# A change to a kernel

A Trainium2 kernel in raw Bass. Each change is traced through the code before it is run; then its result is given, and at the end why.

## The inputs

From the reference program:

~~~python
D_MODEL = 1024
BATCH = 1
SEQ = 1024
DEPTH = 2
HEAD_DIM = 64
A_HEADS = D_MODEL // 4 // HEAD_DIM
A_WIDTH = A_HEADS * HEAD_DIM
B_HEADS = D_MODEL // 2 // (2 * HEAD_DIM)
B_QK = B_HEADS * 2 * HEAD_DIM
B_V = B_HEADS * 2 * HEAD_DIM
C_WIDTH = D_MODEL // 4
MIX_WIDTH = A_WIDTH + B_V + C_WIDTH
IN_COLS = 3 * A_WIDTH + 2 * B_QK + B_V + 3 * C_WIDTH
SPLITS = (A_WIDTH, 2 * A_WIDTH, 3 * A_WIDTH,
          3 * A_WIDTH + B_QK, 3 * A_WIDTH + 2 * B_QK, 3 * A_WIDTH + 2 * B_QK + B_V,
          3 * A_WIDTH + 2 * B_QK + B_V + C_WIDTH, 3 * A_WIDTH + 2 * B_QK + B_V + 2 * C_WIDTH)
DILATED_PATTERNS = ((128, 1), (512, 4), (2048, 16))
Q_BLOCK = 128
CONV_WIDTH = 3
D_FF = ((8 * D_MODEL // 3 + 127) // 128) * 128
ROPE_THETA = 500000.0
ROPE_FRACTION = 4
NORM_EPS = 1e-6
SUBLN_EPS = 1e-5
kernel_name = "hybrid_dilated_diffattn_shortconv_block"
_drawn_inputs = setup_inputs
def setup_inputs(seed: int = 0) -> dict:
    key = jax.random.key(seed)
    ks = jax.random.split(key, 16)
    def nrm(k, shape, scale):
        return jax.random.normal(k, shape, jnp.float32) * scale
    return {
        "x": nrm(ks[0], (BATCH, SEQ, D_MODEL), 1.0),
        "positions": jnp.tile(jnp.arange(SEQ, dtype=jnp.int32)[None, :], (BATCH, 1)),
        "norm_mix_g": 1.0 + nrm(ks[1], (DEPTH, D_MODEL), 0.05),
        "w_in": nrm(ks[2], (DEPTH, D_MODEL, IN_COLS), D_MODEL ** -0.5),
        "lambda_q1": nrm(ks[3], (DEPTH, HEAD_DIM), 0.1),
        "lambda_k1": nrm(ks[4], (DEPTH, HEAD_DIM), 0.1),
        "lambda_q2": nrm(ks[5], (DEPTH, HEAD_DIM), 0.1),
        "lambda_k2": nrm(ks[6], (DEPTH, HEAD_DIM), 0.1),
        "subln_g": 1.0 + nrm(ks[7], (DEPTH, 2 * HEAD_DIM), 0.05),
        "conv_mix_w": nrm(ks[8], (DEPTH, CONV_WIDTH, C_WIDTH), CONV_WIDTH ** -0.5),
        "w_out": nrm(ks[9], (DEPTH, MIX_WIDTH, D_MODEL), MIX_WIDTH ** -0.5),
        "norm_ffn_g": 1.0 + nrm(ks[10], (DEPTH, D_MODEL), 0.05),
        "w_up": nrm(ks[11], (DEPTH, D_MODEL, 2 * D_FF), D_MODEL ** -0.5),
        "conv_ffn_w": nrm(ks[12], (DEPTH, CONV_WIDTH, D_FF), CONV_WIDTH ** -0.5),
        "w_down": nrm(ks[13], (DEPTH, D_FF, D_MODEL), D_FF ** -0.5),
        "final_g": 1.0 + nrm(ks[14], (D_MODEL,), 0.05),
    }
def setup_inputs(seed=0):
    import zlib
    import numpy as np
    out = dict(_drawn_inputs(seed))
    spreads = {}
    factors = {}
    for name, (base, spread) in spreads.items():
        noise = np.random.default_rng([zlib.crc32(name.encode()), seed]).standard_normal(out[name].shape)
        drawn = base * np.exp(spread * noise) if base else spread * noise
        out[name] = __import__('jax').numpy.asarray(drawn.astype(out[name].dtype))
    for name, factor in factors.items():
        out[name] = (out[name] * factor).astype(out[name].dtype)
    return out
~~~

## The kernel

This version passes the check below. Parts that the changes do not touch are left out, as marked.

~~~python
import math
from contextlib import ExitStack
import numpy as np
import concourse.bass as bass
import concourse.mybir as mybir
P = 128
D_MODEL = 1024
SEQ = 1024
DEPTH = 2
HEAD_DIM = 64
A_UNITS = D_MODEL // 4 // P
B_UNITS = D_MODEL // 2 // P
# ... lines 13 to 16 left out
QB = SEQ // P
HALF = 512
# ... lines 19 to 25 left out
NORM_EPS, SUBLN_EPS = 1e-6, 1e-5
# ... lines 27 to 29 left out
ATTENDING = A_UNITS + B_UNITS
# ... lines 31 to 85 left out
FINAL = ATTENDING - 1
# ... lines 87 to 96 left out
SPLIT_BY_POOL = (0, 1, 2, 3, C0)
PENULTIMATE = FINAL - 1
MIX_ORDER = SPLIT_BY_POOL + (C1, PENULTIMATE)
# ... lines 100 to 116 left out
    for layer in range(DEPTH):
# ... lines 118 to 156 left out
def build(nc, x_t, positions, stream, vectors, first_g, rope, identity, causal, dilation, out_t):
# ... lines 158 to 164 left out
    with ctx:
        def sbuf(name, shape, dtype=f32):
            return ctx.enter_context(nc.sbuf_tensor(name, shape, dtype))
        def sem(name):
            return ctx.enter_context(nc.semaphore(name))
        def shared(*tensors):
            with ExitStack() as scope:
                return [scope.enter_context(nc.sbuf_tensor(*tensor)) for tensor in tensors]
# ... lines 173 to 201 left out
        head_sums = sbuf("head_sums", [P, 2, QB])
        factor = sbuf("factor", [P, 2])
        rs = sbuf("rs", [P, 3, QB])
        ps = ctx.enter_context(nc.psum_tensor("ps", [P, 8, HALF], f32))
# ... lines 206 to 227 left out
        def bank(b, n=1):
            return ps[:, b:b + n, :].rearrange("p b t -> p (b t)")
        PROJ, SCORE, TURNED, HEAD = 0, 2, 6, 7
        DOWN = SCORE + 2
        SPARE = SCORE + 2
        IDLE = (SCORE + 1, SCORE + 3)
# ... lines 234 to 238 left out
        OPEN_BANKS = {OPENED[0]: (PROJ, PROJ + 1), OPENED[1]: (SCORE, SCORE + 2)}
# ... lines 240 to 243 left out
        def turning_step(u):
            return 1 if u == FINAL else 0
        def heads_of(u):
            return final_heads if u == FINAL else heads
# ... lines 248 to 261 left out
        dve_seq, act_seq = sem("dve_seq"), sem("act_seq")
# ... lines 263 to 284 left out
        roots_ready = sem("roots_ready")
        heads_ready, heads_turned, mix_kept = sem("heads_ready"), sem("heads_turned"), sem("mix_kept")
        conv_done = sem("conv_done")
        mix_by_pool, mix_hi_done, mix_lo_done = sem("mix_by_pool"), sem("mix_hi_done"), sem("mix_lo_done")
# ... lines 289 to 337 left out
        def _(sp):
            last_in = {}
            def load(n):
# ... lines 341 to 349 left out
                elif kind == NARROW:
                    wide = P * len(EARLY)
                    sp.dma_start(place[:, 0:wide], stream[base + out_rows_tile(FINAL), :, 0:wide])\
# ... lines 353 to 366 left out
            def load_h(layer):
                for n, m in enumerate(MIX_ORDER + (FINAL,)):
                    if m in SPLIT_BY_POOL:
                        sp.wait_ge(mix_by_pool, layer * len(SPLIT_BY_POOL) + n + 1)
# ... lines 371 to 434 left out
        def _(pool):
# ... lines 436 to 567 left out
            def split_mix(layer, m):
# ... lines 569 to 575 left out
                pool.tensor_tensor(lo, h[:, m, :], hi.bitcast(f32), ALU.subtract).then_inc(mix_by_pool, 1)
# ... lines 577 to 582 left out
            for layer in range(DEPTH):
# ... lines 584 to 589 left out
                split_mix(layer, SPLIT_BY_POOL[0])
                pool.wait_ge(half_done, layer * LAYER_HALVES + PROJECTED)
                for m in SPLIT_BY_POOL[1:]:
# ... lines 593 to 609 left out
        def _(pe):
# ... lines 611 to 626 left out
            def take_bank(b):
                if b in held:
                    pe.wait_ge(evac_done, held[b] + 1)
            def half_ends(b, instruction):
                instruction.then_inc(half_done, 1)
                held[b] = half[0]
                half[0] += 1
# ... lines 634 to 637 left out
            def project_half(n, t, b, between={}):
                s = ready(n)
                take_bank(b)
# ... lines 641 to 645 left out
                half_ends(b, ended)
            def out_rows(n, t, b, units, start, stop, between={}):
                s = slot_of(n)
                for u in units:
                    if u in between:
                        between[u]()
                    hi, lo = mixed[u]
                    ended = three_pass(bank(b), s, slice(u * P, (u + 1) * P), hi[:, halves_of_t[t]],
                                       lo[:, halves_of_t[t]], start and u == units[0], stop and u == units[-1])
                return ended
# ... lines 656 to 678 left out
            def first_products(layer):
# ... lines 680 to 682 left out
                for i, (a, x, b) in enumerate(PLAIN):
                    pe.wait_ge(block_ready, blocks[a] + 1)
                    if i < 2:
                        take_bank(b)
# ... lines 687 to 778 left out
            def sum_squares(t):
                pe.wait_ge(partial_ready, seen(partial_ready))
                for b in range(QB // 2):
                    block_of_t = slice(t * HALF + b * P, t * HALF + (b + 1) * P)
                    ended = pe.matmul(ps[:, NORM[t], b:b + 1], squares[0][0][:, block_of_t], ones[:, 0:1],
                                      start=True, stop=True)
                ended.then_inc(sum_done, 1)
            def sum_end(t):
                pe.wait_ge(pairs_ready, DEPTH + t + 1)
                pe.wait_ge(squares_ready[t], KT * (2 * DEPTH + 1))
                for b in range(QB // 2):
                    block_of_t = slice(t * HALF + b * P, t * HALF + (b + 1) * P)
                    for m in (0, SUMMED):
                        ended = pe.matmul(ps[:, NORM[t], b:b + 1], squares[0][m][:, block_of_t], ones[:, 0:1],
                                          start=m == 0, stop=m == SUMMED)
                ended.then_inc(sum_done, 1)
            def sum_first_rows(layer):
# ... lines 796 to 798 left out
                for b in range(QB // 2):
                    for row in rows:
                        ended = pe.matmul(ps[:, NORM[1], b:b + 1], row[:, HALF + b * P:HALF + (b + 1) * P], ones[:, 0:1],
                                          start=row is rows[0], stop=row is rows[-1])
                ended.then_inc(sum_done, 1)
            def sum_last_row(layer):
# ... lines 805 to 807 left out
                for b in range(QB // 2):
                    ended = pe.matmul(ps[:, NORM[1], b:b + 1], row[:, HALF + b * P:HALF + (b + 1) * P], ones[:, 0:1],
# ... lines 810 to 815 left out
            def start_normed(order, fed=None):
                tiles = (next_tile(), next_tile())
                banks = (PROJ, SPARE)
                def heads_of_x(i, t):
                    s, b = ready(tiles[i]), banks[i] + t
                    take_bank(b)
# ... lines 822 to 831 left out
                def rests_of_x(i, t):
# ... lines 833 to 838 left out
                    half_ends(banks[i] + t, ended)
# ... lines 840 to 857 left out
                    project_half(n, 0, THIRD[0], {3: lambda: spread(0), 6: lambda: sum_squares(1)})
                pe.wait_ge(lam_exped, 1)
                project_half(n, 1, THIRD[1], {3 if fed is not None else 1: lambda: spread(1)})
            def scores(g, i):
                keys, queries = (i + 1) * P, slice(i * P, (i + 1) * P)
                for j in (1, 0):
                    if g:
                        pe.wait_ge(top_done, 2 * (g - 1) + 2 - j)
                    for n in range(0, keys, HALF):
                        wide = min(HALF, keys - n)
                        out = ps[:, SCORE + 2 * j + n // HALF, 0:wide]
                        pe.matmul(out, q_split[:, j, queries], k_twice[:, j, n:n + wide], start=True, stop=False)
                        ended = pe.matmul(out, q_split[:, j, queries], k_lo[:, j, n:n + wide], start=False, stop=True)
                    ended.then_inc(score_done, 1)
            def turn_group(g, i, dilated, layer, u, n):
                j, b0, blocks = groups(i, dilated)[n]
                if dilated:
                    pe.wait_ge(exp_done, 2 * g + 2 - j)
                else:
                    pe.wait_ge(prob_ready, plain_steps(layer, u, i))
                if turned[0]:
                    pe.wait_ge(turned_out, turned[0])
                for b in range(blocks):
                    ended = pe.transpose(ps[:, TURNED, b * P:(b + 1) * P], prob[:, g % 2, j, (b0 + b) * P:(b0 + b + 1) * P],
                                         eye[:, :])
                ended.then_inc(turned_done, 1)
                turned[0] += 1
            def attend_group(g, i, dilated, layer, u, n):
                j, b0, blocks = groups(i, dilated)[n]
                count = group_count(layer, u, i) + n
                pe.wait_ge(turned_out, count + 1)
                at = j * HEAD_DIM if dilated else 0
                dims = slice(HEAD_DIM * j, HEAD_DIM * (j + 1)) if dilated else slice(0, P)
                wide = dims.stop - dims.start
                for b in range(b0, b0 + blocks):
                    ended = pe.matmul(ps[:, HEAD, at:at + wide], turned_groups[count % 2][:, (b - b0) * P:(b - b0 + 1) * P],
                                      v_cur[:, b, dims], start=b == 0, stop=b == i)
                return ended
            def turn_v():
                for b in range(QB):
                    ended = pe.transpose(ps[:, IDLE[b // 4], (b % 4) * P:(b % 4 + 1) * P],
                                         v_next[:, b * P:(b + 1) * P], eye[:, :])
                ended.then_inc(v_turned, 1)
            def turn_heads(layer, u):
                if u < A_UNITS:
                    pe.wait_ge(head_out, 2 * (step_of(layer, u, QB - 1) + 1))
                else:
                    pe.wait_ge(heads_ready, layer * B_UNITS + u - A_UNITS + 1)
                for b in range(QB):
                    ended = pe.transpose(ps[:, IDLE[b // 4], (b % 4) * P:(b % 4 + 1) * P],
                                         heads_of(u)[:, b, :], eye[:, :])
                ended.then_inc(heads_turned, 1)
            def attention(layer):
                first_half = layer * LAYER_HALVES
                def first_scores():
                    pe.wait_ge(eye_in, 16)
                    pe.wait_ge(zeros_ready, 2 * (layer + 1))
                    pe.wait_ge(first_ready, layer + 1)
                    pe.wait_ge(first_hi_kept, 4 * (layer + 1))
                    scores(step_of(layer, 0, 0), 0)
                n = next_tile()
                project_half(n, 0, PROJ)
                project_half(n, 1, PROJ + 1, {KT // 2: first_scores})
                left = None
                for u in range(ATTENDING):
                    dilated = u < A_UNITS
                    for i in range(QB):
                        g, todo = step_of(layer, u, i), groups(i, dilated)
                        if i == 3 and u == 0:
                            pe.wait_ge(cur_ready, layer * ATTENDING + 1)
                            pe.wait_ge(hi_kept, 4 * (layer * ATTENDING + 1))
                        if i == 3 and u < FINAL:
                            pe.wait_ge(mix_kept, 2 * (layer * PENULTIMATE + u))
                        elif i == 3:
                            pe.wait_ge(penultimate_lo, 2 * (layer + 1))
                        if i < QB - 1:
                            scores(g + 1, i + 1)
                        if left is not None:
                            attend_group(*left).then_inc(head_done, 1)
                            left = None
# ... lines 938 to 949 stand in the diff
                            turn_v()
                        if u < FINAL:
                            if i % 2 == 0:
                                n = next_tile()
                            project_half(n, i % 2, PROJ + i % 2)
# ... lines 955 to 965 stand in the diff
                                n = next_tile()
                                ready(n)
                            take_bank(PROJ + t)
                            if i < QB - 1:
# ... lines 970 to 975 stand in the diff
                            turn_heads(layer, u - 1)
                        if i == QB - 1 and u < FINAL:
                            pe.wait_ge(cur_ready, layer * ATTENDING + u + 2)
                            pe.wait_ge(hi_kept, 4 * (layer * ATTENDING + u + 2))
                            scores(g + 1, 0)
                        if g:
                            pe.wait_ge(head_out, 2 * g)
                        for m in range(len(todo)):
                            if m + 1 < len(todo):
                                turn_group(g, i, dilated, layer, u, m + 1)
                            if m and m + 1 == len(todo) and i < QB - 1:
                                left = (g, i, dilated, layer, u, m)
                            else:
                                ended = attend_group(g, i, dilated, layer, u, m)
                        if left is None:
                            ended.then_inc(head_done, 1)
            def out_projection(layer):
                opened = [tile[0] - 1] + [next_tile() for _ in OPENED[1:]]
                for n, m in zip(opened, OPENED):
                    ready(n)
                    for t, b in enumerate(OPEN_BANKS[m]):
                        if m == OPENED[0] and t == 0:
                            continue
                        if m == OPENED[0]:
                            take_bank(b)
                        else:
                            pe.wait_ge(top_done, 2 * (step_of(layer, FINAL, QB - 1) + 1))
                        out_rows(n, t, b, MIX_ORDER, True, False)
                    if m == OPENED[0]:
                        turn_heads(layer, FINAL)
                pe.wait_ge(final_lo, 2 * (layer + 1))
                for n, m in zip(opened, OPENED):
                    for t, b in enumerate(OPEN_BANKS[m]):
                        half_ends(b, out_rows(n, t, b, (FINAL,), False, True))
                banks = [b for m in OPENED for b in OPEN_BANKS[m]]
                s = ready(next_tile())
                for n, m in enumerate(EARLY):
                    for t in range(2):
                        b = banks[(2 * n + t) % 4]
                        take_bank(b)
                        half_ends(b, three_pass(bank(b), s, slice(m * P, (m + 1) * P), x_hi[:, FINAL, halves_of_t[t]],
                                                x_lo[:, FINAL, halves_of_t[t]], True, True))
                between = {(7, 1): {4: lambda: sum_squares(0)}, (6, 1): {2: lambda: spread(0)},
                           (5, 1): {5: lambda: sum_first_rows(layer)}}
                late = {}
                for m in LATE:
                    late[m, 0] = late[m, 1] = next_tile()
                late[LATE[0], 1] = next_tile()
                for i, (m, t) in enumerate(LATE_ORDER):
                    b = PROJ + i % 2
                    ready(late[m, t])
                    take_bank(b)
                    half_ends(b, out_rows(late[m, t], t, b, tuple(range(MIX_UNITS)), True, True, between.get((m, t), {})))
            pe.wait_ge(lam_ready, seen(lam_ready))
            pe.matmul(ps[:, HEAD, 0:2 * DEPTH], ones[:, :], lam[:, :], start=True, stop=True).then_inc(lam_summed, 1)
            for layer in range(DEPTH):
                start_normed(tuple(range(KT)), layer - 1 if layer else None)
                attention(layer)
                out_projection(layer)
                for what, n in feed_forward():
                    if what == "up":
                        if n > 1:
                            products(layer, n)
                        elif n:
                            second_products(layer)
                        else:
                            first_products(layer)
                    elif n < PAIRS - 1:
                        down(layer, n)
                    else:
                        last_down(layer)
        @block.scalar
        def _(act):
            seen = Seen()
            turned, block_at = [0], [0]
            def head_tile(m, t, by):
                act.activation(x_hi[:, m, halves_of_t[t]], h[:, m, halves_of_t[t]], ACT.Copy, scale=by)\
                   .then_inc(x_hi_ready, 1)
            def square_tile(out, m, t):
                act.activation(out, h[:, m, halves_of_t[t]], ACT.Square).then_inc(squares_ready[t], 1)
# ... lines 1056 to 1146 left out
            def keep_turned(g, i, dilated, n):
                size = groups(i, dilated)[n][2] * P
                act.wait_ge(turned_done, turned[0] + 1)
                act.activation(turned_groups[turned[0] % 2][:, 0:size], ps[:, TURNED, 0:size], ACT.Copy)\
                   .then_inc(turned_out, 1)
                turned[0] += 1
            def keep_v():
                act.wait_ge(v_turned, seen(v_turned))
                flat = v_cur[:, :, :].rearrange("p b d -> p (b d)")
                for t in range(2):
                    act.activation(flat[:, halves_of_t[t]], bank(IDLE[t]), ACT.Copy).then_inc(v_kept, 1)
            def keep_mix(layer, u):
                act.wait_ge(heads_turned, seen(heads_turned))
                by = 1.0 if u < A_UNITS else gain_of(layer, V_SUBLN_SCALED, 0)
                if u >= PENULTIMATE:
                    for t in range(2):
                        act.activation(x_hi[:, u, halves_of_t[t]], bank(IDLE[t]), ACT.Copy, scale=by)\
                           .then_inc(final_hi if u == FINAL else penultimate_hi, 1)
                else:
                    if layer:
                        act.wait_ge(h_saved[u], 16 * layer)
                    for t in range(2):
                        act.activation(h[:, u, halves_of_t[t]], bank(IDLE[t]), ACT.Copy, scale=by)\
# ... lines 1170 to 1194 left out
            def keep_head(g, i, u):
# ... lines 1196 to 1198 left out
                if dilated:
                    for j in range(2):
                        act.activation(heads[:, i, HEAD_DIM * j:HEAD_DIM * (j + 1)],
                                       ps[:, HEAD, HEAD_DIM * j:HEAD_DIM * (j + 1)], ACT.Copy,
                                       scale=share[:, g % 2, j:j + 1]).then_inc(head_out, 1)
                else:
                    act.activation(heads[:, i, :], ps[:, HEAD, 0:P], ACT.Copy, scale=share[:, g % 2, 0:1])\
                       .then_inc(head_out, 1)
                    act.activation(ps[:, HEAD, P:2 * P], ps[:, HEAD, 0:P], ACT.Square,
                                   scale=share[:, g % 2, 0:1], accum_out=head_sums[:, u // FINAL, i:i + 1]).then_inc(head_out, 1)
            def scale_heads(layer):
                heads = heads_of(PENULTIMATE)
                act.wait_ge(roots_ready, layer + 1)
                for b in range(QB):
                    act.activation(heads[:, b, :], heads[:, b, :], ACT.Copy, scale=rs[:, 2, b:b + 1]).then_inc(act_seq, 1)
                act.wait_ge(act_seq, seen(act_seq, QB))
                act.sem_inc(heads_ready, 1)
            def split_second_channel(layer):
                act.wait_ge(half_done, layer * LAYER_HALVES + PROJECTED)
                act.wait_ge(conv_done, (layer + 1) * C_UNITS)
                act.activation(x_hi[:, C1, :], h[:, C1, :], ACT.Copy).then_inc(mix_hi_done, 1)
            def attention(layer):
# ... lines 1221 to 1223 left out
                for u in range(ATTENDING):
                    dilated = u < A_UNITS
                    for i in range(QB):
# ... lines 1227 to 1235 left out
                        if u < FINAL and i == QB - 2:
                            keep_q(attended + u + 1)
                        if u < FINAL and i == QB - 1:
# ... lines 1239 to 1241 left out
                        if u == FINAL and i == 0:
                            split_second_channel(layer)
                            scale_heads(layer)
                        for n in range(1, many):
                            keep_turned(g, i, dilated, n)
                            if u < FINAL and i == QB - 1 and n == max(1, many - 2):
                                exps(g + 1, 0)
                        keep_head(g, i, u)
                keep_mix(layer, FINAL)
# ... lines 1251 to 1312 left out
            act.activation(lam_exp[:, :], ps[:, HEAD, 0:2 * DEPTH], ACT.Exp).then_inc(lam_exped, 1)
# ... lines 1314 to 1336 left out
        def _(dve):
# ... lines 1338 to 1366 left out
            def rsqrt(sums, width, eps, room, others=None):
                mean, t, y = room
                if others is None:
                    dve.tensor_scalar(mean, sums, 1.0 / width, eps, ALU.mult, ALU.add).then_inc(dve_seq, 1)
                else:
                    dve.scalar_tensor_tensor(mean, sums, 1.0 / width, others, ALU.mult, ALU.add).then_inc(dve_seq, 1)
                dve.wait_ge(dve_seq, seen(dve_seq))
                dve.tensor_scalar(y.bitcast(i32), mean.bitcast(i32), 1, None, ALU.arith_shift_right)\
                   .then_inc(dve_seq, 1)
                dve.wait_ge(dve_seq, seen(dve_seq))
                dve.tensor_scalar(y.bitcast(i32), y.bitcast(i32), -1.0, float(0x5F3759DF), ALU.mult, ALU.add)\
                   .then_inc(dve_seq, 1)
                dve.wait_ge(dve_seq, seen(dve_seq))
                for _ in range(3):
                    dve.scalar_tensor_tensor(t, y, -0.5, mean, ALU.mult, ALU.mult).then_inc(dve_seq, 1)
                    dve.wait_ge(dve_seq, seen(dve_seq))
                    dve.tensor_tensor(t, t, y, ALU.mult).then_inc(dve_seq, 1)
                    dve.wait_ge(dve_seq, seen(dve_seq))
                    dve.scalar_tensor_tensor(y, t, 1.5, y, ALU.add, ALU.mult).then_inc(dve_seq, 1)
                    dve.wait_ge(dve_seq, seen(dve_seq))
                return y
# ... lines 1388 to 1394 left out
                    added = dve.tensor_tensor(rows[0][:, part], other, rows[0][:, part], ALU.add)
                    if m < KT - 1:
                        added.then_inc(dve_seq, 1)
                        dve.wait_ge(dve_seq, seen(dve_seq))
                added.then_inc(partial_ready, 1)
            def first_sums():
                n = QB // 2
                dve.wait_ge(sum_done, seen(sum_done))
                dve.tensor_scalar(rs[:, 2, 0:n], ps[:, NORM[1], 0:n], 1.0 / D_MODEL, NORM_EPS, ALU.mult, ALU.add)\
                   .then_inc(sums_read, 1)
                dve.wait_ge(sums_read, seen(sums_read))
                return rs[:, 2, 0:n]
            def roots(t, others=None):
                dve.wait_ge(sum_done, seen(sum_done))
                n = QB // 2
                room = (rs[:, 0, 0:n], rs[:, 1, 0:n], ps[:, NORM[t], P:P + n])
                y = rsqrt(ps[:, NORM[t], 0:n], D_MODEL, NORM_EPS, room, others)
                blocks = [P, QB // 2, P]
                dve.tensor_tensor(diagonal[:, halves_of_t[t]].rearrange("p (b q) -> p b q", q=P),
                                  eye[:, :].unsqueeze(1).broadcast_to(blocks), y.unsqueeze(2).broadcast_to(blocks),
                                  ALU.mult).then_inc(diag_ready, 1)
            def rotate(x, part=slice(0, SEQ), done=next_ready):
                swap = [p ^ (ROPE_DIMS // 2) for p in range(32)]
                dve.wait_ge(evac_done, half[0])
                dve.stream_shuffle(shuffled[:, part], x[:, part], swap).then_inc(dve_seq, 1)
                dve.wait_ge(dve_seq, seen(dve_seq))
                dve.tensor_tensor(shuffled[:, part], shuffled[:, part], sin_t[:, part], ALU.mult).then_inc(dve_seq, 1)
                dve.tensor_tensor(x[:, part], x[:, part], cos_t[:, part], ALU.mult).then_inc(dve_seq, 1)
                dve.wait_ge(dve_seq, seen(dve_seq, 2))
                dve.tensor_tensor(x[:, part], x[:, part], shuffled[:, part], ALU.add).then_inc(done, 1)
            def keep_k(attended, part=slice(0, SEQ), rotated=None):
                if rotated is None:
                    dve.wait_ge(next_ready, 2 * attended + 2)
                else:
                    dve.wait_ge(first_rotated, rotated)
                if attended % ATTENDING:
                    dve.wait_ge(score_done, 2 * attended * QB)
                dve.tensor_copy(k_twice[low, 0, part], k_next[low, part]).then_inc(dve_seq, 1)
                dve.tensor_copy(k_twice[high, 1, part], k_next[high, part]).then_inc(dve_seq, 1)
            def keep_rests(attended, part=slice(0, SEQ), heads_kept=None, done=cur_ready):
                if heads_kept is None:
                    dve.wait_ge(hi_kept, 4 * attended + 2)
                else:
                    dve.wait_ge(first_hi_kept, heads_kept)
                dve.tensor_tensor(q_split[high, 0, part], q_next[low, part], q_split[low, 0, part].bitcast(f32),
                                  ALU.subtract).then_inc(dve_seq, 1)
                dve.tensor_tensor(q_split[low, 1, part], q_next[high, part], q_split[high, 1, part].bitcast(f32),
                                  ALU.subtract).then_inc(dve_seq, 1)
                dve.wait_ge(dve_seq, seen(dve_seq, 4))
                dve.tensor_tensor(k_lo[low, 0, part], k_next[low, part], k_twice[low, 0, part].bitcast(f32),
                                  ALU.subtract).then_inc(dve_seq, 1)
                dve.tensor_tensor(k_lo[high, 1, part], k_next[high, part], k_twice[high, 1, part].bitcast(f32),
                                  ALU.subtract).then_inc(dve_seq, 1)
                dve.wait_ge(dve_seq, seen(dve_seq, 2))
                dve.sem_inc(done, 1)
            def tops(layer, u, i):
                g, keys, dilated = step_of(layer, u, i), (i + 1) * P, u < A_UNITS
                mask = dilated_mask if dilated else causal_mask
                if g >= 2:
                    before = (layer, u, i - 1) if i else (layer, u - 1, QB - 1) if u else (layer - 1, FINAL, QB - 1)
                    dve.wait_ge(turned_done, group_count(*before))
                for j in (1, 0):
                    dve.wait_ge(score_done, 2 * g + 2 - j)
                    dve.tensor_tensor_reduce(out=prob[:, g % 2, j, 0:keys], in0=bank(SCORE + 2 * j, 2)[:, 0:keys],
                                             in1=mask[:, SEQ - keys:SEQ], scale=-SCALE,
                                             scalar=3e38, op0=ALU.add, op1=ALU.min,
                                             accum_out=neg_top[:, g % 2, j:j + 1]).then_inc(top_done, 1)
            def shares(layer, u, i):
                g, at = step_of(layer, u, i), step_of(layer, u, i) % 2
                dve.wait_ge(exp_done, 2 * g + 2)
                dve.reciprocal(share[:, at, :], total[:, at, :]).then_inc(share_ready, 1)
                if u < A_UNITS:
                    return
                dve.wait_ge(share_ready, g + 1)
                keys = (i + 1) * P
                p0, p1 = prob[:, at, 0, 0:keys], prob[:, at, 1, 0:keys]
                dve.scalar_tensor_tensor(factor[:, at:at + 1], share[:, at, 1:2], gain_of(layer, V_NEG_LAM, 0),
                                         total[:, at, 0:1], ALU.mult, ALU.mult).then_inc(dve_seq, 1)
                dve.wait_ge(dve_seq, seen(dve_seq))
                dve.scalar_tensor_tensor(p0, p1, factor[:, at:at + 1], p0, ALU.mult, ALU.add).then_inc(prob_ready, 1)
# ... lines 1475 to 1481 stand in the diff
                y = rsqrt(head_sums[:, u // FINAL, :], P, SUBLN_EPS, [rs[:, n, :] for n in range(3)])
                for b in range(QB):
                    dve.tensor_scalar(heads[:, b, :], heads[:, b, :], y[:, b:b + 1], None, ALU.mult)\
                       .then_inc(dve_seq, 1)
                dve.wait_ge(dve_seq, seen(dve_seq, QB))
                dve.sem_inc(heads_ready, 1)
            def gate(channel):
                dve.wait_ge(evac_done, half[0])
                dve.tensor_tensor(gated_x, h[:, channel, :], gated_x, ALU.mult).then_inc(dve_seq, 1)
                dve.wait_ge(dve_seq, seen(dve_seq))
            def convolve(layer, channel):
                out, taps = h[:, channel, :], V_CONV_MIX + TAPS * (channel - C0)
                dve.tensor_scalar(out, gated_x, gain_of(layer, taps, 2), None, ALU.mult).then_inc(dve_seq, 1)
                dve.wait_ge(dve_seq, seen(dve_seq))
                for back in (1, 2):
                    dve.scalar_tensor_tensor(out[:, back:], gated_x[:, 0:SEQ - back], gain_of(layer, taps, 2 - back),
                                             out[:, back:], ALU.mult, ALU.add).then_inc(dve_seq, 1)
                    dve.wait_ge(dve_seq, seen(dve_seq))
            def gate_out(channel):
                dve.wait_ge(evac_done, half[0])
                dve.tensor_tensor(h[:, channel, :], gated_b, h[:, channel, :], ALU.mult).then_inc(conv_done, 1)
            def split_second_channel():
                dve.wait_ge(mix_hi_done, seen(mix_hi_done))
                dve.tensor_tensor(x_lo[:, C1, :], h[:, C1, :], x_hi[:, C1, :].bitcast(f32), ALU.subtract)\
                   .then_inc(mix_lo_done, 1)
            def rest_of_turned(layer, u, rounded, rested):
                dve.wait_ge(rounded, 2 * (layer + 1))
                for t in range(2):
                    dve.scalar_tensor_tensor(x_lo[:, u, halves_of_t[t]], bank(IDLE[t]),
                                             gain_of(layer, V_SUBLN_SCALED, 0),
                                             x_hi[:, u, halves_of_t[t]].bitcast(f32), ALU.mult, ALU.subtract)\
                       .then_inc(rested, 1)
            def evacuate_projection(layer, u, i):
                unit, group = DURING[u][i // 2]
                if unit < ATTENDING:
                    out = (q_next[:, :], k_next[:, :], v_next[:, :])[group]
                    if group == K and i % 2 == 0:
                        dve.wait_ge(hi_kept, 4 * (layer * ATTENDING + u + 1))
                    if group == V and i % 2 == 0:
                        dve.wait_ge(v_turned, layer * ATTENDING + u + 1)
                else:
                    out = (gated_b, h[:, unit, :], gated_x)[group]
                    if layer and group == GATED_C:
                        dve.wait_ge(h_saved[unit], 16 * layer)
                    if layer and group == GATED_H:
                        dve.wait_ge(h_saved[4], 16 * layer)
                evacuate(i % 2, out, PROJ + i % 2)
            def attention(layer):
                attended = layer * ATTENDING
                first, second = halves_of_t
                evacuate(0, q_next[:, :], PROJ)
                evacuate(0, k_next[:, :], SPARE)
                roots(1)
                if layer:
                    dve.wait_ge(h_saved[5], 16 * layer)
                    dve.wait_ge(tables_back, 32 * layer)
                else:
                    dve.wait_ge(tables_in, 16 * 4)
                rotate(q_next, first, first_rotated)
                dve.wait_ge(first_rotated, 2 * layer + 1)
                rotate(k_next, first, first_rotated)
                keep_k(attended, first, 2 * layer + 2)
                dve.wait_ge(rstd_ready, seen(rstd_ready))
                evacuate(1, q_next[:, :], PROJ + 1)
                evacuate(1, k_next[:, :], SPARE + 1)
                keep_rests(attended, first, 4 * layer + 2, first_ready)
                for t in range(2):
                    evacuate(t, v_next[:, :], THIRD[t])
                dve.wait_ge(first_hi_kept, 4 * layer + 2)
                evacuate(0, q_next[:, :], PROJ)
                dve.wait_ge(masks_in, 32 * (layer + 1))
                tops(layer, 0, 0)
                rotate(q_next, second)
                shares(layer, 0, 0)
                for u in range(ATTENDING):
                    for i in range(QB):
                        if i < QB - 1:
                            tops(layer, u, i + 1)
                            if i == 0 and u > A_UNITS:
                                norm_heads(layer, u - 1)
# ... lines 1562 to 1567 stand in the diff
                            keep_rests(attended, second)
                            evacuate(1, q_next[:, :], PROJ + 1)
                            if layer == 0:
                                lambdas()
                        if u < FINAL and i == QB - 2:
                            keep_k(attended + u + 1)
                            keep_rests(attended + u + 1)
                        if u < FINAL:
                            evacuate_projection(layer, u, i)
                        elif i == 2:
                            for t in range(2):
                                add_out(layer, EARLY[0], t, PROJ + t)
                        elif 2 < i < QB - 1:
                            add_out(layer, EARLY[(i - 1) // 2], (i + 1) % 2, PROJ + (i + 1) % 2)
                        if u < FINAL and i == 1:
                            rotate(q_next)
                        if u < FINAL and i == 3:
                            rotate(k_next)
                        if u == 1 and i == 0:
                            convolve(layer, C0)
                        if u == 0 and i == QB - 1:
                            gate(C0)
                        if u == 1 and i == QB - 1:
                            gate_out(C0)
                        if u == 3 and i == QB - 1:
                            gate(C1)
                        if u == 4 and i == 0:
# ... lines 1595 to 1602 stand in the diff
                            tops(layer, u + 1, 0)
                            shares(layer, u + 1, 0)
                norm_heads(layer, FINAL)
            def out_projection(layer):
                rest_of_turned(layer, FINAL, final_hi, final_lo)
                banks = [b for m in OPENED for b in OPEN_BANKS[m]]
                for n, m in enumerate(OPENED):
                    for t in range(2):
                        add_out(layer, m, t, banks[2 * n + t])
                for n, m in enumerate(EARLY):
                    for t in range(2):
                        add_out(layer, m, t, banks[(2 * n + t) % 4])
                for n, (m, t) in enumerate(LATE_ORDER[:3]):
                    add_out(layer, m, t, PROJ + n % 2)
            def first_blocks(layer):
                norm, rows = 2 * layer + 1, range(KT // 2)
                def take(x, k):
                    m, t = {"B11": (k, 0), "B21": (KT // 2 + k, 0), "B12": (k, 1), "B22": (KT // 2 + k, 1)}[x]
                    if x == "B22":
                        dve.wait_ge(b21_kept, layer * KT // 2 + k + 1)
                    dve.scalar_tensor_tensor(raw(x, k), h[:, m, halves_of_t[t]], gain_of(layer, V_FFN_G, m),
                                             bank(NORM[t]), ALU.mult, ALU.mult).then_inc(xn_ready, 1)
                def form(x, k, ahead, other, op):
                    dve.wait_ge(b_lo_ready, rested(layer, ahead, k))
                    dve.wait_ge(xn_ready, made(layer, other, k))
                    by = kept_b21[:, k, :] if other == "B21" else raw(other, k)
                    dve.tensor_tensor(raw(x, k), raw(ahead, k), by, op).then_inc(xn_ready, 1)
                def rest(x, k):
                    dve.wait_ge(b_hi_ready, rounded(layer, x, k))
                    hi, lo = x_blocks[x]
                    dve.tensor_tensor(lo[:, k, :], raw(x, k), hi[:, k, :].bitcast(f32), ALU.subtract)\
                       .then_inc(b_lo_ready, 1)
                def add_late(n):
                    add_out(layer, *LATE_ORDER[n], PROJ + n % 2)
                partial(norm, 0, SUMMED_FFN)
                roots(0)
                add_late(3)
                dve.wait_ge(squares_ready[1], KT * norm + SUMMED_FFN + 1)
                dve.tensor_tensor(squares[1][0][:, HALF:], bank(LAST_SQUARES[1]), squares[1][0][:, HALF:], ALU.add)\
                   .then_inc(partial_ready, 1)
                dve.wait_ge(spread_done, 2 * norm + 1)
                for k in rows:
                    take("B11", k)
                for k in rows:
                    rest("B11", k)
                add_late(4)
                for k in rows:
                    take("B21", k)
                rest("B21", 0)
                rest("B21", 1)
                others = first_sums()
                add_late(5)
                rest("B21", 2)
                rest("B21", 3)
                roots(1, others)
                dve.wait_ge(b_lo_ready, rested(layer, "B21", rows[-1]))
                dve.wait_ge(spread_done, 2 * norm + 2)
                take("B22", 0)
                for x, after in (("B22", "B12"), ("B12", None)):
                    for k in rows[1:]:
                        take(x, k)
                        rest(x, k - 1)
                    if after:
                        take(after, 0)
                        rest(x, rows[-1])
                form("T3", 0, "B22", "B12", ALU.subtract)
                rest("B12", rows[-1])
                for x, ahead, other, op in (("T3", "B22", "B12", ALU.subtract), ("T2", "T3", "B11", ALU.add)):
                    for k in rows[1:]:
                        form(x, k, ahead, other, op)
                        rest(x, k - 1)
                    if x == "T3":
                        form("T2", 0, "T3", "B11", ALU.add)
                    rest(x, rows[-1])
                convolve_gates(layer, 0)
                dve.sem_inc(conv_ready, 1)
                for k in rows:
                    form("T4", k, "T2", "B21", ALU.subtract)
                dve.wait_ge(first_out, 4 * (layer + 1))
                dve.sem_inc(combined, PRODUCTS)
# ... lines 1683 to 1885 left out
    for layer in range(DEPTH):
# ... lines 1887 to 1913 left out
    for layer in range(DEPTH):
# ... lines 1915 to 1947 left out
~~~

## The check

Each version is built for the chip and then run in the instruction-level simulator with its race detector on. The run must end, and the outputs must be finite and agree with the reference within bounds. A version can fail by a data race, a semaphore race, a deadlock, NaN or inf, wrong values, a read of memory that it has not written, or a refusal by the build. The simulator fills memory that was never written with NaN and refuses most reads of bytes that still belong to an earlier tile.

## Change 1, to the kernel above

~~~diff
--- before.py
+++ after.py
@@ -938,12 +938,15 @@
                         if u == FINAL and i == 0:
                             n = next_tile()
                             ready(n)
-                            take_bank(PROJ)
                             pe.wait_ge(mix_by_pool, layer * len(SPLIT_BY_POOL) + 1)
-                            out_rows(n, 0, PROJ, MIX_ORDER[:1], True, False)
+                            for t in range(2):
+                                take_bank(PROJ + t)
+                                out_rows(n, t, PROJ + t, MIX_ORDER[:1], True, False)
                         if u == FINAL and i == 1:
-                            pe.wait_ge(mix_by_pool, layer * len(SPLIT_BY_POOL) + 3)
-                            out_rows(n, 0, PROJ, MIX_ORDER[1:3], False, False)
+                            for m in (2, 3):
+                                pe.wait_ge(mix_by_pool, layer * len(SPLIT_BY_POOL) + m + 1)
+                                for t in range(2):
+                                    out_rows(n, t, PROJ + t, MIX_ORDER[m:m + 1], False, False)
                         turn_group(g, i, dilated, layer, u, 0)
                         if i == 0:
                             pe.wait_ge(evac_done, first_half + PROJECTED_V[u])
@@ -955,11 +958,10 @@
                         elif i == 2:
                             pe.wait_ge(mix_by_pool, len(SPLIT_BY_POOL) * (layer + 1))
                             pe.wait_ge(mix_lo_done, layer + 1)
-                            out_rows(n, 0, PROJ, MIX_ORDER[3:-1], False, False)
+                            out_rows(n, 0, PROJ, MIX_ORDER[4:-1], False, False)
                             pe.wait_ge(penultimate_lo, 2 * (layer + 1))
                             half_ends(PROJ, out_rows(n, 0, PROJ, MIX_ORDER[-1:], False, True))
-                            take_bank(PROJ + 1)
-                            half_ends(PROJ + 1, out_rows(n, 1, PROJ + 1, MIX_ORDER, True, True))
+                            half_ends(PROJ + 1, out_rows(n, 1, PROJ + 1, MIX_ORDER[4:], False, True))
                         elif i > 2:
                             t = (i + 1) % 2
                             if t == 0:
@@ -970,6 +972,10 @@
                                 half_ends(PROJ + t, out_rows(n, t, PROJ + t, MIX_ORDER, True, True))
                             else:
                                 out_rows(n, t, PROJ + t, MIX_ORDER, True, False)
+                        if u == FINAL and i == 0:
+                            pe.wait_ge(mix_by_pool, layer * len(SPLIT_BY_POOL) + 2)
+                            for t in range(2):
+                                out_rows(n, t, PROJ + t, MIX_ORDER[1:2], False, False)
                         if i == 0:
                             pe.wait_ge(v_kept, 2 * (layer * ATTENDING + u + 1))
                         if u and i == turning_step(u):
@@ -1475,7 +1481,7 @@
             def norm_heads(layer, u):
                 dve.wait_ge(head_out, 2 * (step_of(layer, u, QB - 1) + 1))
                 if u == PENULTIMATE:
-                    in_bank = rsqrt(head_sums[:, u // FINAL, :], P, SUBLN_EPS, (rs[:, 0, :], rs[:, 1, :], ps[:, PROJ + 1, 0:QB]))
+                    in_bank = rsqrt(head_sums[:, u // FINAL, :], P, SUBLN_EPS, (rs[:, 0, :], rs[:, 1, :], ps[:, IDLE[0], 0:QB]))
                     dve.tensor_copy(rs[:, 2, :], in_bank).then_inc(roots_ready, 1)
                     return
                 heads = heads_of(u)
@@ -1562,6 +1568,8 @@
                             if u == 0 and i == 0:
                                 dve.wait_ge(next_ready, 2 * attended + 1)
                                 rotate(k_next, second)
+                            if u == FINAL and i == 1:
+                                split_second_channel()
                             shares(layer, u, i + 1)
                         if u == 0 and i == 0:
                             keep_k(attended, second)
@@ -1595,8 +1603,6 @@
                             convolve(layer, C1)
                         if u == 4 and i == 5:
                             gate_out(C1)
-                        if u == FINAL and i == 0:
-                            split_second_channel()
                         if u == FINAL and i == 1:
                             rest_of_turned(layer, PENULTIMATE, penultimate_hi, penultimate_lo)
                         if u < FINAL and i == QB - 1:
~~~

### Trace

1. Hunks in order.
- PE, u == FINAL, i == 0: `take_bank` and the first `out_rows` now cover PROJ and PROJ + 1 (banks 0 and 1), unit MIX_ORDER[0].
- PE, i == 1: units MIX_ORDER[2] and [3] go into both banks, with `mix_by_pool` waits of base + 3 and base + 4.
- PE, i == 2: bank 0 takes MIX_ORDER[4:-1] and then the last unit. Bank 1 takes MIX_ORDER[4:] with start False, and its `take_bank` is gone.
- PE, i == 0, later in the step: MIX_ORDER[1] into both banks after `mix_by_pool` base + 2.
- DVE `norm_heads(PENULTIMATE)`: the third rsqrt room moves from `ps[:, PROJ + 1, 0:QB]` to `ps[:, IDLE[0], 0:QB]`.
- DVE: `split_second_channel()` moves from the end of FINAL i == 0 to between `tops(FINAL, 2)` and `shares(FINAL, 2)` at i == 1.

2. Numbers. D_MODEL // 4 // 128 = 2, so A_UNITS = 2, B_UNITS = 4, ATTENDING = 6, FINAL = 5, PENULTIMATE = 4. With C0 and C1 as the two channel units after them (6 and 7; their definitions are left out), MIX_ORDER = (0, 1, 2, 3, 6, 7, 4). Banks: PROJ 0, SCORE 2, TURNED 6, HEAD 7, IDLE = (3, 5). Scores of j = 0 use bank 2, and bank 3 once keys exceed 512; j = 1 uses banks 4 and 5.

3. Does each accumulation still cover each unit once? Bank 0: unit 0 (start), then 1, then 2, 3, then 6, 7, then 4 (stop). Bank 1: 0 (start), 1, 2, 3, then 6, 7, 4 (stop). Each is seven units. In `out_rows`, start applies only where `start and u == units[0]`, so the later calls accumulate. TensorE completes matmuls in program order, and other matmuls between these calls name other banks, so no foreign `first_mm` clears bits in banks 0 or 1. The sums are complete.

4. Is bank 1 free when its first unit arrives at i == 0? `take_bank(PROJ + 1)` waits for `held[1] + 1`, the evacuation of the half projected at u = 4, i = 7. DVE issues it in `evacuate_projection(layer, 4, 7)`, before FINAL starts. The old rsqrt scratch in bank 1 would have met this matmul, and it has moved away. Dropping the `take_bank` at i == 2 leaves nothing unguarded, since the bank has been owned since i == 0.

5. Are the units split before they are read? The pool splits in order 0, 1, 2, 3, 6, and each split increments `mix_by_pool` on its last subtraction. PE waits base + 1 for unit 0, + 2 for unit 1, + 3 and + 4 for units 2 and 3, and + 5 before unit 6. Unit 7 needs `mix_lo_done`, waited at i == 2. Unit 4 needs `penultimate_lo`, waited before bank 0's last unit and therefore before bank 1's on the same queue. Part of `split_mix` is left out, but each count names the right member.

6. Could the new PE waits stall for ever? The pool's printed gate is `half_done` at PROJECTED. Its value is not printed, though the old code also waited on these splits inside FINAL, at + 1 and then + 3. The new + 2 wait at i == 0 follows `turn_v`, and the fourth split needs unit 3, whose heads are turned during u = 4. No printed line makes a split depend on PE work of FINAL.

7. Can the moved DVE split deadlock? It waits `mix_hi_done`, which ACT raises at FINAL i == 0 after `half_done` PROJECTED and `conv_done`. DVE completes `gate_out(C1)` at u = 4, i = 5. DVE reaches the new place after `tops(FINAL, 2)`, whose scores PE issues at i == 1, before the i == 2 wait on `mix_lo_done`. The increment comes from work that does not need i == 2 of PE. This closes.

8. Is the moved scratch legal? In rsqrt, mean is `rs[:, 0, :]`, t is `rs[:, 1, :]` and y is in PSUM. `scalar_tensor_tensor(y, t, 1.5, y, ...)` has one PSUM input, and the writes are 4-byte. At most one tensor input comes from PSUM in every step, so the operands are fine. The width 0:8 is inside bank 3.

9. Who else uses bank 3 while y lives there? DVE reaches the scratch at u = 5, i = 0: `tops(layer, FINAL, 1)`, then `norm_heads(layer, 4)`, which waits `head_out` for step (4, 7). It then writes bank 3, columns 0 to 7, eleven times over (two seed operations, then three Newton rounds). Correction: y is written by the shift, the subtraction from the constant and one operation per Newton round, five writes in all, with reads between them and a last read in `dve.tensor_copy(rs[:, 2, :], in_bank)`.

10. The old reader of bank 3, `tops(4, 7)` with 1024 keys, ran earlier on DVE and is covered by the `head_out` wait for step (4, 7), and PE's scores into it were complete before that. The past side closes. Scores for (5, 0) and (5, 1) need 128 and 256 keys, so they stay in banks 2 and 4.

11. What does PE do next with bank 3? In the same step, u = 5 and i = 0, PE runs `scores(g + 1, 1)`, the two `out_rows`, `turn_group(g, 0, ..., 0)`, then `pe.wait_ge(evac_done, first_half + PROJECTED_V[u])` and `turn_v()`. Inside, `pe.transpose(ps[:, IDLE[b // 4], (b % 4) * P:...], v_next[...])` with b = 0 writes bank 3, columns 0 to 127, over the eight columns of y. The branch is `i == 0` for every u, FINAL included, since unit 5's V must be turned too.

12. Does any wait put `turn_v` after the rsqrt? The PE waits ahead of it are:
- `take_bank(0)` and `take_bank(1)`, on evacuations DVE issued in u = 4.
- `mix_by_pool` base + 1, from the pool's first unit.
- `prob_ready` for step (5, 0), from `shares(layer, 5, 0)`, issued by DVE at the end of u = 4.
- `turned_out`, for groups through (4, 7).
- `evac_done` for V of unit 5, evacuated during u = 4.

Each of these is met by work in front of `norm_heads(layer, 4)`. The only signal after the rsqrt is `roots_ready`, and in the printed code only ACT's `scale_heads` waits for it. PE sees its effect through `heads_ready` in `turn_heads(layer, 4)`, at FINAL i == 1, after `turn_v`.

13. Does a wait put the rsqrt after `turn_v` and `keep_v` instead? DVE waits `score_done` for (5, 1), issued by PE before `turn_v`; `turned_done` at `group_count(layer, 5, 0)`, which counts groups through (4, 7); and `head_out` for (4, 7). None follows `v_turned` or `v_kept`. A `v_turned` wait exists in `evacuate_projection`, only for u < FINAL. So neither direction is ordered.

14. Consequence. PE writes and DVE reads and writes share bank 3, the same partitions and the same bytes. ACT's `keep_v` reads bank 3 as well, against the DVE writes. The Trainium skill's PSUM page says two engines on one bank and quadrant at once raise a collision, and that the guard must be by semaphore per bank. On bad timing, y becomes a V value or v_cur gets eight rsqrt columns. The old place, bank 1, was protected because its next PE write came only after `penultimate_lo`, downstream of `roots_ready`.

15. Weighing. The accumulation, the pool waits and the moved split hold up. The unordered sharing of bank 3 between `norm_heads(PENULTIMATE)` and `turn_v` at FINAL i == 0 occurs in layer 0 already. Wrong values would be a timing-dependent result of the same fault; the missing order exists on every schedule and is met first by the race detector. The forecast is a data race on PSUM bank 3.

Verdict before the run: it fails with a data race (chance of passing: 4 in 100).

### Result

The version failed with a data race.

~~~text
PsumBankConflict: PSUM bank conflict (core 0): DVE WRITE(ps) and the earlier PE WRITE(ps) both use PSUM bank 3, partitions 0-31, and nothing orders them: the earlier instruction is PE instruction #1998 and engine DVE is only synchronized with PE instructions through #1987.
Prior Instruction I-6217 :  PE Matmult out=[dt.float32@ps_set+1920:[[4096, 128], [1, 128]]] in=[dt.float32@eye_set:[[128, 128], [1, 128]], dt.float32@v_next_set+384:[[1024, 128], [1, 128]]] start_tensor_calc=True stop_tensor_calc=True is_transpose=True tile_size=(128, 128) tile_position=(0, 0) 
Current Instruction I-21267 : DVE TensorScalarPtr wait:S[dve_seq]>=221 out=[dt.int32@ps_set+1536:[[4096, 128], [1, 8]]] in=[dt.int32@rs_set:[[24, 128], [1, 8]], 1] op0=AluOpType.arith_shift_right reverse0=False op1=AluOpType.bypass reverse1=False apply_transpose=False is_tensor_scalar_addr=False is_scalar_tensor_tensor=False is_tensor_tensor_scan=False negate_second_output=False  update:S[dve_seq]++1
~~~

## Trying a fix

Steps 9 to 13 found it. PE #1998 is a `turn_v` transpose into bank 3, offset 1920; the DVE shift of `rsqrt` writes `ps` offset 1536, the `IDLE[0]` scratch. DVE is synchronized only through PE #1987. The root needs a home that PE never writes: `rs[:, 2, :]`.

~~~diff
--- before.py
+++ after.py
@@ -1482,6 +1482,6 @@
                 dve.wait_ge(head_out, 2 * (step_of(layer, u, QB - 1) + 1))
                 if u == PENULTIMATE:
-                    in_bank = rsqrt(head_sums[:, u // FINAL, :], P, SUBLN_EPS, (rs[:, 0, :], rs[:, 1, :], ps[:, IDLE[0], 0:QB]))
-                    dve.tensor_copy(rs[:, 2, :], in_bank).then_inc(roots_ready, 1)
+                    rsqrt(head_sums[:, u // FINAL, :], P, SUBLN_EPS, [rs[:, n, :] for n in range(3)])
+                    dve.sem_inc(roots_ready, 1)
                     return
                 heads = heads_of(u)
~~~

All three `rsqrt` rooms are now in SBUF, as for the other units, so banks 1 and 3 are free of DVE scratch for this root. `rsqrt` waits for its last write before `sem_inc` raises `roots_ready` once per layer. ACT's earlier readings of `rs[:, 2]` precede the `head_out` counts that DVE waits for. No space is added. The residual risk is a fault hidden behind this one, in left-out lines or in the moved split and pool waits. Chance of passing: 88 in 100.

The patched version passed the check.

The pass confirms that the race is gone and that the early products in banks 0 and 1, the pool waits and the moved `split_second_channel` hold together; it was not run on a chip. The patch cures the fault: it removes the shared bank and adds no wait. It gives up only the PSUM scratch and its `tensor_copy`, and keeps every overlap the change added. The other `rsqrt` scratch in PSUM is the one in `roots`, in bank `NORM[t]`. The definition of `NORM` is left out, so the printed lines do not show that banks 1 and 3 are free of all DVE scratch.

## Why change 1 failed

The deciding rule is the PSUM page's in the Trainium skill: two engines on one bank and quadrant must be kept apart by a semaphore, whichever columns they touch. In the old bank, PE's next write waited for `penultimate_lo`, which comes only after ACT has waited for `roots_ready`. A collision brings wrong or lost data, so on a chip the results can be wrong (not run there).

The trace in hindsight. The forecast was right. Steps 11 to 13 decided it, and they hold but for two points in step 12.

Step 12 calls `roots_ready` the only signal after the rsqrt, which is false as worded. DVE's `shares(layer, 5, 1)` follows it and raises `share_ready` and `prob_ready`. PE waits on `prob_ready` in `turn_group`, but for step (5, 1) only at i == 1, after `turn_v`, so nothing changes. Step 9's "eleven times" was corrected there to five writes of y, and five recounts correctly.

Step 12's list of PE waits is incomplete: it omits `ready(n)` and the `top_done` wait inside `scores`. The latter is met by `tops(layer, 5, 0)`, issued at the end of u = 4, so the conclusion stands.

Step 14 stresses the same bytes; the reported pair shares the bank and partitions but no bytes. The eight columns of y are covered by transpose b = 0.

Steps 2, 5, 6, 12 and 13 lean on left-out definitions of C0, `split_mix`, PROJECTED, PROJECTED_V and `group_count`. The message settles the missing order. The products, pool waits and moved split that steps 3 to 7 accept all stand in the patched version, which passed.

To carry over. When scratch moves to another PSUM bank, list the other engines' accesses to the same quadrants of the new bank, before and after it, and find for each a chain of waits that puts it before the scratch's first write or after its last access. A bank that looks idle between its usual users may be filled by another engine's transposes.
